# A change to a kernel

A Trainium2 kernel in raw Bass. Each change is traced through the code before it is run; then its result is given, and at the end why.

## The inputs

From the reference program:

~~~python
D_MODEL = 1024
BATCH = 1
SEQ = 256
DEPTH = 1
DEC_BATCH = 8
DEC_SEQ = 8
PAST_LEN = 2048
PAGE_SIZE = 128
LRU_WIDTH = D_MODEL
LRU_HEADS = 16
LRU_BLOCK = LRU_WIDTH // LRU_HEADS
LRU_C = 8.0
CONV_A_WIDTH = 4
SC_WIDTH = D_MODEL
CONV_B_WIDTH = 3
IN_WIDTH = 2 * LRU_WIDTH + 3 * SC_WIDTH + 2 * D_MODEL
N_EXPERTS = 32
TOP_K = 4
D_FF = D_MODEL
SWIGLU_LIMIT = 7.0
SWIGLU_ALPHA = 1.702
MOE_BLOCK = 128
LN_EPS = 1e-5
DEEPNORM_ALPHA = (2.0 * DEPTH) ** 0.25
DEEPNORM_BETA = (8.0 * DEPTH) ** -0.25
kernel_name = "hawk_shortconv_moe_deepnorm_step"
_drawn_inputs = setup_inputs
def setup_inputs(seed: int = 0) -> dict:
    key = jax.random.key(seed)
    ks = jax.random.split(key, 26)
    nrm = lambda k, shape, scale: scale * jax.random.normal(k, shape, jnp.float32)
    u = jax.random.uniform(ks[9], (DEPTH, LRU_WIDTH), jnp.float32, 0.9, 0.999)
    a0 = u ** (1.0 / LRU_C)
    lru_lambda = jnp.log(a0) - jnp.log1p(-a0)
    return {
        "x_prompt": nrm(ks[0], (BATCH, SEQ, D_MODEL), 1.0),
        "x_sample": nrm(ks[1], (DEC_BATCH, DEC_SEQ, D_MODEL), 1.0),
        "state_rglru_h": nrm(ks[2], (DEPTH, DEC_BATCH, LRU_WIDTH), 0.5),
        "state_rglru_conv": nrm(ks[3], (DEPTH, DEC_BATCH, CONV_A_WIDTH - 1, LRU_WIDTH), 1.0),
        "state_shortconv": nrm(ks[4], (DEPTH, DEC_BATCH, CONV_B_WIDTH - 1, SC_WIDTH), 1.0),
        "w_in": nrm(ks[5], (DEPTH, D_MODEL, IN_WIDTH), D_MODEL ** -0.5),
        "b_in": nrm(ks[6], (DEPTH, IN_WIDTH), 0.02),
        "conv_a_w": nrm(ks[7], (DEPTH, CONV_A_WIDTH, LRU_WIDTH), CONV_A_WIDTH ** -0.5),
        "conv_a_b": nrm(ks[8], (DEPTH, LRU_WIDTH), 0.02),
        "lru_wa": nrm(ks[10], (DEPTH, LRU_HEADS, LRU_BLOCK, LRU_BLOCK), LRU_BLOCK ** -0.5),
        "lru_ba": nrm(ks[11], (DEPTH, LRU_WIDTH), 0.02),
        "lru_wx": nrm(ks[12], (DEPTH, LRU_HEADS, LRU_BLOCK, LRU_BLOCK), LRU_BLOCK ** -0.5),
        "lru_bx": nrm(ks[13], (DEPTH, LRU_WIDTH), 0.02),
        "lru_lambda": lru_lambda,
        "conv_b_w": nrm(ks[14], (DEPTH, CONV_B_WIDTH, SC_WIDTH), CONV_B_WIDTH ** -0.5),
        "w_out": nrm(ks[15], (DEPTH, D_MODEL, D_MODEL), DEEPNORM_BETA * D_MODEL ** -0.5),
        "ln1_g": 1.0 + nrm(ks[16], (DEPTH, D_MODEL), 0.02),
        "ln1_b": nrm(ks[17], (DEPTH, D_MODEL), 0.02),
        "router_w": nrm(ks[18], (DEPTH, D_MODEL, N_EXPERTS), D_MODEL ** -0.5),
        "router_b": nrm(ks[19], (DEPTH, N_EXPERTS), 0.01),
        "w_gu": nrm(ks[20], (DEPTH, N_EXPERTS, D_MODEL, 2 * D_FF), D_MODEL ** -0.5),
        "b_gu": nrm(ks[21], (DEPTH, N_EXPERTS, 2 * D_FF), 0.02),
        "w_down": nrm(ks[22], (DEPTH, N_EXPERTS, D_FF, D_MODEL), DEEPNORM_BETA * D_FF ** -0.5),
        "b_down": nrm(ks[23], (DEPTH, N_EXPERTS, D_MODEL), 0.02),
        "ln2_g": 1.0 + nrm(ks[24], (DEPTH, D_MODEL), 0.02),
        "ln2_b": nrm(ks[25], (DEPTH, D_MODEL), 0.02),
    }
def setup_inputs(seed=0):
    import zlib
    import numpy as np
    out = dict(_drawn_inputs(seed))
    spreads = {}
    factors = {'lru_ba': 8.0,
     'lru_bx': 7.129,
     'router_b': 3.084,
     'b_gu': 8.0,
     'b_down': 6.379,
     'ln2_g': 2.85,
     'ln2_b': 2.807}
    for name, (base, spread) in spreads.items():
        noise = np.random.default_rng([zlib.crc32(name.encode()), seed]).standard_normal(out[name].shape)
        drawn = base * np.exp(spread * noise) if base else spread * noise
        out[name] = __import__('jax').numpy.asarray(drawn.astype(out[name].dtype))
    for name, factor in factors.items():
        out[name] = (out[name] * factor).astype(out[name].dtype)
    return out
~~~

## The kernel

This version passes the check below. Parts that the changes do not touch are left out, as marked.

~~~python
from contextlib import ExitStack
import concourse.bass as bass
from concourse import mybir
P = 128
D = 1024
KC = D // P
SEQ, DB, DS = 256, 8, 8
NS = DB * DS
T = SEQ + NS
TILES = [(0, P), (P, P), (2 * P, NS)]
IN_W = 7 * D
NP = 7 * KC
RING = 4
SLOTS, UNITS = 11, 6
HALVED = (0, 1, 2, 4, 10)
SLOT_OF = (2, 0, 1, 4, 3, 5, 6, 7, 8, 9, 10)
FREED, SPLIT = SLOTS, SLOTS + 4
WIDE = 4 * D
LOOP = 14
ALONE = (0, LOOP, LOOP + 2)
AHEAD, FIRST_X = 3, 3
NE, TOPK, FF = 32, 4, 1024
ROWS = 64
MAX_EXTRA = T * TOPK // ROWS
NB = (T + ROWS - 1) // ROWS
HALF = 512
ALPHA = 2.0 ** 0.25
EPS = 1e-5
LIMIT, SW_ALPHA = 7.0, 1.702
XA, GA, BG, CG, V, MA, MB = range(7)
ORDER = [XA, CG, V, GA, BG, MA, MB]
CAW, CAB, LBA, LBX, LAM, CBW, BIN = 0, 32, 40, 48, 56, 64, 88
NPRM = BIN + 7 * KC
ALU = mybir.AluOpType
ACT = mybir.ActivationFunctionType
AX_X = mybir.AxisListType.X
# ... lines 37 to 41 left out
XB, TB, CB = 2, 3, (4, 6, 4)
NEXT_LAST = ((1, 6), (0, 4), (2, 2))
LAST_SUMS = ((1, 6), (0, 4), (2, 0))
T_ORDER = (2, 0, 1)
XT_BANK = {2: 5, 0: 0, 1: 2}
LG_BANK = {2: 4, 0: 5, 1: 0}
EARLY = {4: 2, 5: 3, 6: 0, 7: 1}
PREV, LIST = LOOP - 1, 24
LOWEST, HIGHEST = -3.0e38, 3.0e38
class Chain:
    def __init__(self, eng, sem):
        self.eng, self.sem, self.n, self.off = eng, sem, 0, 0
    def __call__(self, ins):
        ins.then_inc(self.sem, 1)
        self.n += 1
        self.eng.wait_ge(self.sem, self.off + self.n)
def hybrid_layer(nc, x_prompt, x_sample, state_h, state_conv, state_sc, w_in, b_in, conv_a_w,
# ... lines 59 to 63 left out
    with ctx:
        def sb(name, shape, dt=F32):
            return ctx.enter_context(nc.sbuf_tensor(name, shape, dt))
        def sem(name):
            return ctx.enter_context(nc.semaphore(name))
        base = -(-nc.sbuf_base // 32) * 32
        size = (nc.sbuf_usable_end - base) // 32 * 32
        ctx.enter_context(nc.sbuf_tensor("arena", [P, size // 4], F32))
        slot = 4 * WIDE
        XT, X1 = SLOTS * slot, SLOTS * slot + 12 * D
        MID = X1 + 12 * D
        MID_SIZE = 10 * D
        at = [MID + MID_SIZE]
        def place(name, shape, offset, dt=F32):
            return nc.alloc_sbuf_tensor_at(name, shape, dt, offset=base + offset)
        def small_tile(name, shape, dt=F32):
            n = 4
            for d in shape[1:]:
                n *= d
            at[0] += -(-n // 32) * 32
            assert at[0] <= size, at[0] - size
            return place(name, shape, at[0] - -(-n // 32) * 32, dt)
        ring = place("ring", [P, 2 * SLOTS, WIDE // 2], 0)
        raw = place("raw", [P, RING, KC, P], 8 * slot)
        w_hi = place("w_hi", [P, RING, KC, P], 9 * slot, F32R)
        w_lo = place("w_lo", [P, RING, KC, P], 4 * slot, F32R)
        dsm = place("dsm", [P, 2 * D], 7 * slot + 8 * D)
        bias_raw = place("bias_raw", [P, 3 * HALF], 2 * slot)[:, :]
        dat = [0]
        def in_dsm(n):
            dat[0] += n
            assert dat[0] <= 2 * D
            return dsm[:, dat[0] - n:dat[0]]
# ... lines 97 to 109 left out
        st_rows = x1[:, 2, :]
        x_hi = place("x_hi", [P, KC, T], 6 * slot, F32R)
        x_lo = place("x_lo", [P, KC, T], 6 * slot + 10 * D, F32R)
        ln_b = place("ln_b", [P, D], 7 * slot)[:, :]
        ln_g = place("ln_g", [P, D], 7 * slot + 4 * D)[:, :]
# ... lines 115 to 141 left out
        PS = ctx.enter_context(nc.psum_tensor("PS", [P, 8, HALF], F32))
# ... lines 143 to 149 left out
        def halves(ap):
            return ap.rearrange("p (a n) -> p a n", a=2)
        def pr(t):
            return t[:, 0:SEQ]
        def sm(t):
            return t[:, SEQ:T].rearrange("p (b s) -> p b s", b=DB)
# ... lines 156 to 158 left out
        def y_rows(a, low):
            first = ROWS * (a ^ low)
            return ys[first:first + ROWS, a, :]
# ... lines 162 to 170 left out
        def route(n):
            rat[0] += n
            assert rat[0] <= D
            return x_tok[:, 2, rat[0] - n:rat[0]]
# ... lines 175 to 188 left out
        prm_in, st_in, wab_in, misc_in, ln_in = (sem(n) for n in
                                                 ("prm_in", "st_in", "wab_in", "misc_in", "ln_in"))
        raw_in = [sem(f"raw_in{j}") for j in range(RING)]
        hi_ok, lo_ok = sem("hi_ok"), sem("lo_ok")
        wout_in = [sem(f"wout_in{j}") for j in range(4)]
        bias_in, bias_hi, bias_ok = sem("bias_in"), sem("bias_hi"), sem("bias_ok")
# ... lines 195 to 199 left out
        x_turned, prm_turned, st_turned = sem("x_turned"), sem("prm_turned"), sem("st_turned")
        proj_done, proj_taken = sem("proj_done"), sem("proj_taken")
        gates_done, gates_taken = sem("gates_done"), sem("gates_taken")
        wcur_ok = sem("wcur_ok")
        prm_ok = sem("prm_ok")
        xa_free, cv_free, xc_ok, block_ok = sem("xa_free"), sem("cv_free"), sem("xc_ok"), sem("block_ok")
        t_ok, sq_ok = sem("t_ok"), sem("sq_ok")
        xlo_ok = sem("xlo_ok")
        wout_done, shifted = sem("wout_done"), sem("shifted")
        second_read, mix2hi_ok, mix2lo_ok = sem("second_read"), sem("mix2hi_ok"), sem("mix2lo_ok")
# ... lines 210 to 234 left out
        def out_rows(j):
            return ring[:, (4, 7, 16, 17)[j], :].rearrange("p (k n) -> p k n", k=2)
        HALF_K = KC // 2
# ... lines 238 to 241 left out
        def half_of(n, h):
            if n == 0:
                return ring[:, 5 + h, :]
            if n == 4 and h == 0:
                return x_tok[:, 0:2, :].rearrange("p a n -> p (a n)")
            return ring[:, 2 * SLOT_OF[n % SLOTS] + h, :]
        def rows_at(n):
            return [half_of(n, k // 2)[:, k % 2 * D:(k % 2 + 1) * D] for k in range(4)]
# ... lines 250 to 252 left out
        def mix_of(t, ks=slice(0, HALF_K)):
            return mixT[:, ks, t * P:(t + 1) * P]
# ... lines 255 to 257 left out
        def placed(n):
            e, u = n // UNITS, n % UNITS
            if e < NE - 2:
                return e, u
            n -= UNITS * (NE - 2)
            return (NE - 2 + n // 4, n % 4) if n < 8 else (NE - 2 + (n - 8) // 2, 4 + n % 2)
        def landed(n, it):
            twice = 2 if (n - UNITS * LOOP) % SLOTS < 2 * UNITS - SLOTS else 1
            return it * (16 * twice) + 16 * (n // SLOTS + 1 + (n % SLOTS in HALVED))
        def rows_in(i):
            return i + 1 if i < LOOP + 2 else i + 2
        @block.sync
        def _(sp):
            def load_piece(q):
                if q >= RING:
                    sp.wait_ge(lo_ok, q - RING + 1)
                col = ORDER[q % 7] * D + (q // 7) * P
                sp.dma_start(raw[:, q % RING], win_v[:, :, col:col + P]).then_inc(raw_in[q % RING], 16)
            def rows_of_unit(n, e):
                first, u = placed(n)
                e = ds(first if e is None else e, 1)
                if u < 4:
                    return 2, w_gu[0, e, 2 * u * P:2 * (u + 1) * P, :].rearrange("a (p j) n -> p (a j) n", j=2)
                u -= 4
                return 4, w_down[0, e, 4 * u * P:4 * (u + 1) * P, :].rearrange("a (p j) n -> p (a j) n", j=4)
            def load_unit(n, e=None):
                k, src = rows_of_unit(n, e)
                h = 2 * SLOT_OF[n % SLOTS]
                sp.dma_start(ring[:, h:h + 2, :].rearrange("p h (j n) -> p (h j) n", j=k // 2), src)\
                  .then_inc(unit_in[n % SLOTS], 16)
            def load_half(n, j):
                k, src = rows_of_unit(n, None)
                k //= 2
                return sp.dma_start(half_of(n, j).rearrange("p (j n) -> p j n", j=k), src[:, j * k:(j + 1) * k, :])
# ... lines 292 to 296 left out
            for src, n in ((conv_a_w, 32), (conv_a_b, 8), (lru_ba, 8), (lru_bx, 8), (lru_lambda, 8), (conv_b_w, 24)):
                v = src[0] if n > 8 else src
                sp.dma_start(vrows[rows:rows + n, 0, :], v.rearrange("a (c p) -> (a c) p", p=P)).then_inc(prm_in, 16)
                rows += n
# ... lines 301 to 306 left out
            sp.wait_ge(zero_ok, 1)
            for a, w in enumerate((lru_wa, lru_wx)):
                for j in range(2):
                    sp.dma_start(wab[64 * j:64 * j + 64, a, :, 64 * j:64 * j + 64],
# ... lines 311 to 320 left out
            def load_out(j):
                sp.dma_start(out_rows(j), wout_v[:, 2 * j:2 * j + 2, :]).then_inc(wout_in[j], 16)
            for q in range(7, NP):
                load_piece(q)
                if q % 4 == 3 and 7 <= q < 7 + 4 * (KC + 2):
                    k = (q - 7) // 4
                    if k < 4:
# ... lines 328 to 336 left out
            for j in range(2, 4):
                sp.wait_ge(lo_ok, NP - 6 + 2 * j)
                load_out(j)
            sp.wait_ge(proj_done, NP)
            sp.dma_start(ln_b, ln1_b[0:1, :].to_broadcast([P, D])).then_inc(ln_in, 16)
            load_unit(6)
# ... lines 343 to 361 left out
            for n in range(SLOTS, UNITS * (LOOP + 2)):
# ... lines 363 to 366 left out
                elif n == SPLIT:
                    load_half(n, 1).then_inc(unit_in[4], 16)
                else:
                    load_unit(n)
            sp.wait_ge(items_ok, 1)
            n_loop = sp.value_load(pairs[0:1, 0:1], min_val=1, max_val=1 + MAX_EXTRA // 2)
            n_more = sp.value_load(pairs[0:1, 1:2], min_val=0, max_val=MAX_EXTRA // 2)
            with sp.If(n_loop > 1):
                with sp.Fori(1, n_loop) as it:
                    for s in range(2):
                        e = sp.value_load(items[0:1, 0, ds(2 * it + (s + 1), 1)], min_val=0, max_val=NE - 1)
                        for u in range(UNITS):
                            j = UNITS * s + u
                            before = (j - SLOTS if j >= SLOTS else
                                      j - 2 * UNITS if j >= 2 * UNITS - SLOTS else j + SLOTS - 2 * UNITS)
                            sp.wait_ge(used, it * (2 * UNITS) + (UNITS * LOOP + before + 1))
                            load_unit(UNITS * LOOP + j, e)
# ... lines 384 to 387 left out
                sp.wait_ge(used, n_more * (2 * UNITS) + (n - SLOTS + 1))
                for h in range(2):
                    load_half(n, h).then_inc(last_in[n % 2 * 2 + h], 16)
            sp.wait_ge(used, n_more * (2 * UNITS) + (UNITS * NE - SLOTS + 1))
            sp.dma_start(ln2g, ln2_g[0:1, :].to_broadcast([P, D])).then_inc(ln2_in, 16)
            sp.dma_start(ln2b, ln2_b[0:1, :].to_broadcast([P, D])).then_inc(ln2_in, 16)
            for q, (t, _) in enumerate(LAST_SUMS):
                t0, n = TILES[t]
                sp.wait_ge(out_ok, q + 1)
                dst = y_prompt[0, t0:t0 + n, :] if t < 2 else y_sample.rearrange("b s d -> (b s) d")
                sp.dma_start(dst, x1[0:n, t, :]).then_inc(out_sem, 16)
            sp.wait_ge(out_sem, 48)
        @block.gpsimd
        def _(pool):
            pool.memset(ident[:, :], 0.0).then_inc(pool_own, 1)
            pool.memset(upper[:, :], 1.0).then_inc(pool_own, 1)
            pool.memset(ones[:, :], 1.0).then_inc(const_ok, 1)
            pool.wait_ge(pool_own, 2)
            pool.affine_select(out=ident[:, :], in_=ident[:, :], compare_op=ALU.not_equal, fill=1.0,
                               base=0, pattern=[[-1, P]], channel_multiplier=1).then_inc(const_ok, 1)
            pool.affine_select(out=upper[:, :], in_=upper[:, :], compare_op=ALU.is_gt, fill=0.0,
                               base=0, pattern=[[1, P]], channel_multiplier=-1).then_inc(const_ok, 1)
            pool.memset(wab, 0.0).then_inc(zero_ok, 1)
            pool.memset(rb[:, NE:], 0.0).then_inc(pad_ok, 1)
            pool.iota(iota, pattern=[[1, ROWS]], base=1, channel_multiplier=0,
                      allow_small_or_imprecise_dtypes=True).then_inc(const_ok, 1)
            pool.iota(row_no[:, :], pattern=[[0, 1]], base=0, channel_multiplier=1,
                      allow_small_or_imprecise_dtypes=True).then_inc(const_ok, 1)
        @block.scalar
        def _(act):
            def split_high(q):
                act.wait_ge(raw_in[q % RING], 16 * (q // RING + 1))
                if q >= RING:
                    act.wait_ge(proj_done, q - RING + 1)
                act.activation(w_hi[:, q % RING], raw[:, q % RING], ACT.Copy).then_inc(hi_ok, 1)
            act.dma_start(x_tok[0:NS, 2, :], x_sample.rearrange("b s d -> (b s) d")).then_inc(x_in[2], 16)
            for k in range(KC):
                if k == FIRST_X:
                    split_high(0)
                act.wait_ge(x_turned, k + 1)
                act.activation(x_hi[:, k, :], PS[:, k, 0:T], ACT.Copy).then_inc(proj_taken, 1)
            for q in range(1, AHEAD):
                split_high(q)
            act.wait_ge(prm_turned, 1)
            act.activation(prm, PS[:, 6, 0:NPRM], ACT.Copy).then_inc(gates_taken, 1)
            act.wait_ge(st_turned, 1)
            act.activation(stT, PS[:, 7, 0:KC * 48].rearrange("p (k r) -> p k r", k=KC), ACT.Copy)\
               .then_inc(gates_taken, 1)
            split_high(AHEAD)
            act.wait_ge(prm_ok, 1)
            act.activation(spt[:, 0, :], spt[:, 1, :], ACT.Exp, scale=-1.0).then_inc(prm_ok, 1)
            for q in range(NP):
                c, j = q // 7, q % 7
                m = ORDER[j]
                bias = prm[:, BIN + m * KC + c:BIN + m * KC + c + 1]
                if 0 < q < NP - AHEAD:
                    split_high(q + AHEAD)
                if q == 5:
                    act.wait_ge(prm_ok, 3)
                if q == 8:
                    act.wait_ge(bias_in, 128)
                    act.activation(bias4[:, :, :].rearrange("p b n -> p (b n)"), bias_raw, ACT.Copy)\
                       .then_inc(bias_hi, 1)
                if j == 3 and c in EARLY:
                    k = EARLY[c]
                    act.wait_ge(wout_in[k // 2], 16)
                    act.activation(out_hi[:, k, :], out_rows(k // 2)[:, k % 2, :], ACT.Copy).then_inc(outhi_ok, 1)
                if j == 4 and c == KC - 1:
                    act.wait_ge(wcur_ok, KC)
                    act.wait_ge(block_ok, HALF_K + 1)
                    for t in range(2):
                        act.activation(mix_s[:, t, 0], mix_of(t), ACT.Copy).then_inc(mixhi_ok, 1)
                act.wait_ge(proj_done, q + 1)
                ps = PS[:, j % 6, 0:T]
                if m == XA:
                    act.wait_ge(xa_free, c + 1)
                    act.activation(xa_p[:, 3:259], pr(ps), ACT.Identity, bias=bias)
                    act.activation(xa_s[:, :, 3:11], sm(ps), ACT.Identity, bias=bias).then_inc(proj_taken, 1)
                elif m in (CG, V, BG):
                    if m == CG:
                        act.wait_ge(block_ok, c + 1)
                    act.activation({CG: cgt, V: vt, BG: bgt}[m], ps, ACT.Identity, bias=bias).then_inc(proj_taken, 1)
                elif m == GA:
                    act.activation(gel, ps, ACT.Gelu_apprx_tanh, bias=bias).then_inc(proj_taken, 1)
                else:
                    dst, o = (tma, c) if m == MA else (tmb, KC + c)
                    act.activation(dst, ps, ACT.Tanh, bias=bhalf[:, o:o + 1], scale=0.5).then_inc(proj_taken, 1)
                if j == 6:
                    act.wait_ge(gates_done, 2 * c + 2)
                    act.activation(ti, PS[:, 7, 0:T], ACT.Tanh, bias=ghalf[:, KC + c:KC + c + 1], scale=0.5)\
                       .then_inc(gates_taken, 1)
                    act.activation(tr, PS[:, 6, 0:T], ACT.Tanh, bias=ghalf[:, c:c + 1], scale=0.5)\
                       .then_inc(gates_taken, 1)
                    act.wait_ge(gates_taken, 2 * c + 4)
                    act.activation(tr, tr, ACT.Tanh, bias=sp2[:, c:c + 1], scale=sp2[:, c:c + 1]).then_inc(t_ok, 1)
                    act.wait_ge(t_ok, c + 1)
                    act.activation(sq, tr, ACT.Sqrt).then_inc(sq_ok, 1)
            def turned(q):
                t0, n = TILES[T_ORDER[q]]
                act.wait_ge(x1_turned, q + 1)
                b = XT_BANK[T_ORDER[q]]
                if n == P:
                    src = PS[:, b:b + 2, :].rearrange("p a (k m) -> p (a k) m", m=P)
                else:
                    src = PS[:, b, :].rearrange("p (k m) -> p k m", m=n)
                act.activation(xT[:, :, t0:t0 + n], src, ACT.Copy).then_inc(x1T_ok, 1)
            for k in range(HALF_K):
                act.wait_ge(wout_in[2 + k // 2], 16)
                act.activation(out2_hi[:, k, :], out_rows(2 + k // 2)[:, k % 2, :], ACT.Copy).then_inc(out2hi_ok, 1)
            act.wait_ge(block_ok, KC + 1)
            for t in range(2):
                act.activation(mix2_hi[:, t], mix_of(t, slice(HALF_K, KC)), ACT.Copy).then_inc(mix2hi_ok, 1)
            act.wait_ge(wout_done, 1)
            act.activation(x1[0:NS, 2, HALF:D], PS[64:64 + NS, 4, :], ACT.Copy).then_inc(shifted, 1)
            for q, t in enumerate(T_ORDER):
                n = TILES[t][1]
                act.wait_ge(var_ok, q + 1)
                act.activation(mv[0:n, t, 3:4], mv[0:n, t, 2:3], ACT.Sqrt).then_inc(std_ok, 1)
                if q == 1:
                    turned(0)
            turned(1)
            t0, n = TILES[T_ORDER[2]]
            for h in range(2):
                act.wait_ge(x1_turned, 3 + h)
                act.activation(xT[:, 4 * h:4 * h + 4, t0:t0 + n],
                               PS[:, XT_BANK[T_ORDER[2]] + h, :].rearrange("p (k m) -> p k m", m=n), ACT.Copy)\
                   .then_inc(x1T_ok, 1)
            act.wait_ge(so_turned, 1)
            act.activation(so_rows.rearrange("r (a n) -> r a n", a=2), PS[0:54, 6:8, :], ACT.Copy)\
               .then_inc(so_ok, 1)
            act.wait_ge(top_ok, 3)
            act.activation(ek, ek, ACT.Exp).then_inc(exp_ok, 1)
            def take_xg(count):
                act.wait_ge(xg_done, count)
                act.activation(xg_sb, PS[:, XB, :], ACT.Copy).then_inc(xg_ok, 1)
            def take_xgT(count):
                act.wait_ge(tx_done, count)
                act.activation(xgT_f, PS[:, TB, :], ACT.Copy).then_inc(xgT_ok, 1)
            take_xg(1)
            take_xgT(1)
            act.wait_ge(pos_turned, 1)
            act.activation(posT4[:, :], PS[:, 6, 0:T], ACT.Copy).then_inc(posT_ok, 1)
            act.wait_ge(so_ok, 1)
            row = 0
            for dst, n in ((h_prompt[0], 1), (h_sample[0], 8), (conv_prompt[0, 0], 3),
                           (conv_sample[0].rearrange("b j d -> (b j) d"), 24), (sc_prompt[0, 0], 2),
                           (sc_sample[0].rearrange("b j d -> (b j) d"), 16)):
                act.dma_start(dst, so_rows[row:row + n, :]).then_inc(so_out, 16)
                row += n
            def one_expert(i, it):
                act.wait_ge(gm_ok, 2 * it + (i + 1))
                act.activation(th, gm, ACT.Tanh, scale=SW_ALPHA / 2).then_inc(th_ok, 1)
                if i + 1 < NE:
                    take_xg(2 * it + (rows_in(i) + 1))
                act.wait_ge(ht_done, 2 * it + (i + 1))
                act.activation(hT_f, PS[:, TB, :], ACT.Copy, scale=0.5).then_inc(hT_ok, 1)
                if i + 1 < NE:
                    take_xgT(2 * it + (rows_in(i) + 1))
                act.wait_ge(used, 2 * UNITS * it + UNITS * (i + 1))
                for a in range(2):
                    act.activation(y_rows(a, 0), PS[64 * a:64 * a + 64, XB, :], ACT.Copy).then_inc(yhi_ok, 1)
# ... lines 549 to 565 left out
            act.activation(hT_f, PS[:, TB, :], ACT.Copy, scale=0.5).then_inc(hT_ok, 1)
            take_xgT(twice + rows_in(i))
            act.wait_ge(gm_ok, twice + (i + 1))
            act.activation(th_last, gm, ACT.Tanh, scale=SW_ALPHA / 2).then_inc(th_ok, 1)
            act.wait_ge(ht_done, twice + (i + 1))
            act.activation(th_last, PS[:, TB, :], ACT.Copy, scale=0.5).then_inc(hT_ok, 1)
            for missing, bank in ((2, XB), (0, 1)):
                act.wait_ge(used, 2 * UNITS * n_more + (UNITS * NE - missing))
                for a in range(2):
                    act.activation(y_rows(a, 0), PS[64 * a:64 * a + 64, bank, :], ACT.Copy).then_inc(yhi_ok, 1)
            for q, (t, _) in enumerate(LAST_SUMS):
                n = TILES[t][1]
                act.wait_ge(sum_ok, q + 1)
                act.activation(mean[0:n, t:t + 1], total[0:n, t:t + 1], ACT.Copy, scale=-1.0 / D).then_inc(mean_ok, 1)
                act.wait_ge(mean_ok, q + 1)
                act.activation(squares[0:n, :], y_acc[0:n, t, :], ACT.Square, bias=mean[0:n, t:t + 1],
                               accum_out=square[0:n, t:t + 1]).then_inc(square_ok, 1)
            act.wait_ge(spread2_ok, 1)
            act.activation(root, spread, ACT.Sqrt).then_inc(root_ok, 1)
            act.wait_ge(so_out, 96)
        @block.tensor
        def _(pe):
            mm = pe.matmul
            def keep_warm(n, bank):
                for _ in range(n):
                    mm(PS[:, bank, :], ones_r[:, :], bias4[:, 0, :], start=True, stop=True)
            def keep_busy(n, bank):
                for _ in range(n):
                    mm(PS[:, bank, 0:P], ones[:, :], ones[:, :], start=True, stop=True)
            pe.wait_ge(const_ok, 1)
            keep_busy(12, 7)
            pe.wait_ge(const_ok, 5)
            def turn_tokens(t, k):
                t0, n = TILES[t]
                return pe.transpose(PS[:, k, t0:t0 + n], x_tok[0:n, t, k * P:(k + 1) * P], ident[0:n, 0:n])
            pe.wait_ge(x_in[0], 16)
            for k in range(KC):
                turn_tokens(0, k)
            pe.wait_ge(x_in[2], 16)
            pe.wait_ge(x_in[1], 16)
            for k in range(KC):
                turn_tokens(2, k)
                turn_tokens(1, k).then_inc(x_turned, 1)
            def turn_rows():
                pe.wait_ge(prm_in, 112)
                pe.transpose(PS[:, 6, 0:BIN], vrows[0:BIN, 0, :], ident[0:BIN, 0:BIN])
                pe.transpose(PS[:, 6, BIN:NPRM], vrows[0:7 * KC, 1, :], ident[0:7 * KC, 0:7 * KC])\
                  .then_inc(prm_turned, 1)
                pe.wait_ge(st_in, 48)
                for k in range(KC):
                    last = pe.transpose(PS[:, 7, k * 48:(k + 1) * 48], st_rows[0:48, k * P:(k + 1) * P],
                                        ident[0:48, 0:48])
                last.then_inc(st_turned, 1)
            for q in range(NP):
                c, j = q // 7, q % 7
                pe.wait_ge(lo_ok, q + 1)
                if q > 0:
                    pe.wait_ge(proj_taken, 7 * c + {0: 8, 6: 9}.get(j, j + 2))
                for k in range(KC):
                    if q == 0:
                        pe.wait_ge(xlo_ok, k + 1)
                    for n, (w, x) in enumerate(((w_hi, x_hi), (w_hi, x_lo), (w_lo, x_hi))):
                        last = mm(PS[:, j % 6, 0:T], w[:, q % RING, k, :], x[:, k, :],
                                  start=(k == 0 and n == 0), stop=(k == KC - 1 and n == 2))
                last.then_inc(proj_done, 1)
                if q == 0:
                    turn_rows()
                if j == 6:
                    pe.wait_ge(wcur_ok, c + 1)
                    pe.wait_ge(xc_ok, c + 1)
                    pe.wait_ge(gates_taken, 2 * c + 2)
                    for a in range(2):
                        mm(PS[:, 6 + a, 0:T], wcur[:, a, :], xc, start=True, stop=True).then_inc(gates_done, 1)
            pe.wait_ge(proj_taken, KC + 7 * KC)
            def project(k):
                t0, n = TILES[2]
                for a in range(2):
                    last = mm(PS[64 * a:64 * a + n, 4, :], mixT[:, k, t0:t0 + n],
                              out_rows(k // 2)[:, k % 2, a * HALF:(a + 1) * HALF], start=(k == 0), stop=(k == KC - 1))
                return last
            def project_split(t, a, second, ks=range(HALF_K)):
                cols = slice(a * HALF, (a + 1) * HALF)
                for k in ks:
                    if second:
                        pe.wait_ge(out2lo_ok, k + 1)
                        x_hi2, x_lo2 = mix2_hi[:, t, k, :], mix2_lo[:, HALF_K + k, t * P:(t + 1) * P]
                        w_hi2, w_lo2 = out2_hi[:, k, cols], out2_lo[:, k, cols]
                    else:
                        x_hi2, x_lo2 = mix_s[:, t, 0, k, :], mix_s[:, t, 1, k, :]
                        w_hi2, w_lo2 = out_hi[:, k, cols], out_lo[:, k, cols]
                    for n, (x, w) in enumerate(((x_hi2, w_hi2), (x_lo2, w_hi2), (x_hi2, w_lo2))):
                        last = mm(PS[:, 2 * t + a, :], x, w, start=(not second and k == 0 and n == 0),
                                  stop=(second and k == HALF_K - 1 and n == 2))
                return last
            for k in range(KC - 1):
                pe.wait_ge(block_ok, k + 2)
                pe.wait_ge(wout_in[k // 2], 16)
                last = project(k)
                if k == HALF_K - 1:
                    last.then_inc(first_read, 1)
            last.then_inc(second_read, 1)
            pe.wait_ge(outlo_ok, 2 * HALF_K)
            pe.wait_ge(mixlo_ok, 2)
            for a in range(2):
                project_split(0, a, False)
            pe.wait_ge(block_ok, KC + 1)
            project(KC - 1).then_inc(wout_done, 1)
            pe.wait_ge(mix2lo_ok, 2)
            for a in range(2):
                project_split(0, a, True).then_inc(wout_done, 1)
            for ks in (range(2), range(2, HALF_K)):
                for a in range(2):
                    last = project_split(1, a, False, ks)
                last.then_inc(first_free, 1)
            for a in range(2):
                project_split(1, a, True).then_inc(wout_done, 1)
            def turn_x1(q, half=None):
                n = TILES[T_ORDER[q]][1]
                pe.wait_ge(x1_ok, q + 1 + (half or 0))
                for k in range(KC) if half is None else range(4 * half, 4 * half + 4):
                    b = XT_BANK[T_ORDER[q]] + (k * n) // HALF
                    o = (k * n) % HALF
                    last = pe.transpose(PS[:, b, o:o + n], x1[0:n, T_ORDER[q], k * P:(k + 1) * P], ident[0:n, 0:n])
                last.then_inc(x1_turned, 1)
            def logits(q):
                t = T_ORDER[q]
                t0, n = TILES[t]
                out = PS[0:n, LG_BANK[t], t * NE:(t + 2) * NE]
                mm(out, ones[0:1, 0:n], rb[0:1, :], start=True, stop=False)
                pe.wait_ge(x1T_ok, q + 1)
                for k in range(KC):
                    if q == 2 and k == KC // 2:
                        pe.wait_ge(x1T_ok, q + 2)
                    blocks = min(2, KC - k)
                    last = mm(out[:, 0:blocks * NE], xT[:, k, t0:t0 + n],
                              rw[:, k:k + blocks, :].rearrange("p a e -> p (a e)"), start=False, stop=(k == KC - 1))
                return last
# ... lines 703 to 718 left out
            pe.wait_ge(mask_ok, 1)
            mm(PS[:, 5, 0:3 * NE], upper_r[:, :], mask[:, :, :].rearrange("p t e -> p (t e)"), start=True, stop=False)
            mm(PS[:, 5, NE:3 * NE], ones_r[:, :], mask[:, 0:2, :].rearrange("p t e -> p (t e)"),
               start=False, stop=False)
            mm(PS[:, 5, 2 * NE:3 * NE], ones_r[:, :], mask[:, 0, :], start=False, stop=True).then_inc(rank_done, 1)
            for t in range(3):
                last = mm(PS[:, 4, 3 * NE:4 * NE], ones_r[:, :], mask[:, t, :], start=(t == 0), stop=(t == 2))
            last.then_inc(cnt_done, 1)
            keep_warm(3, 1)
            pe.wait_ge(so_ok, 1)
            def gather(count):
                pe.wait_ge(oh_ok, count)
                for t, (t0, n) in enumerate(TILES):
                    for a in range(2):
                        last = mm(PS[64 * a:64 * a + 64, XB, :], onehot[0:n, t, :],
                                  x1[0:n, t, a * HALF:(a + 1) * HALF], start=(t == 0), stop=(t == 2))
                last.then_inc(xg_done, 1)
            def turn_x(src, done):
                for v in range(2):
                    for j in range(2):
                        last = pe.transpose(PS[:, TB, (2 * v + j) * P:(2 * v + j + 1) * P],
                                            src[:, 2 * P * v + j:2 * P * (v + 1):2], ident[:, :])
                last.then_inc(done, 1)
            def turn_h(src, done):
                for j in range(4):
                    last = pe.transpose(PS[:, TB, j * P:(j + 1) * P], src[:, j:HALF:4], ident[:, :])
                last.then_inc(done, 1)
            def combine(t, par, bank):
                t0, n = TILES[t]
                for a in range(2):
                    last = mm(PS[0:n, bank + a, :], onehotT[:, par, t0:t0 + n], ys[:, a, :], start=True, stop=True)
                last.then_inc(c_done, 1)
            gather(1)
            def turn_tables():
                pe.wait_ge(pos_ok, 1)
                for t, (t0, n) in enumerate(TILES):
                    last = pe.transpose(PS[:, 6, t0:t0 + n], pos4[0:n, t], ident[0:n, 0:n])
                last.then_inc(pos_turned, 1)
                pe.wait_ge(tab_ok, 1)
                for a in range(2):
                    last = mm(PS[0:1, 5, 128 + a * NE:128 + (a + 1) * NE], tabc[:, a:a + 1], ident[:, 0:NE],
                              start=True, stop=True)
                last.then_inc(tab_done, 1)
            def unit(n, it):
                pe.wait_ge(unit_in[n % SLOTS], landed(n, it))
                if n == FREED:
                    pe.wait_ge(freed_in, 16)
                if n == SPLIT:
                    pe.wait_ge(split_in, 16)
                return rows_at(n)
            def chosen(par):
                return esel4[:, par].rearrange("p a r -> p (a r)")
            def add_bias(par):
                for b in range(2):
                    mm(PS[:, b, :], chosen(par), bias4[:, b, :], start=True, stop=False)
            def add_down_bias(par, bank):
                mm(PS[:, bank, :], chosen(par), bias4[:, 2, :], start=True, stop=False)
            def one_expert(i, it):
                s, n = i % 2, UNITS * i
                def sum_up(t):
                    combine(t, 1 - s, CB[t])
# ... lines 780 to 786 left out
                for u in range(4):
                    if i == 0 and u == 2:
                        turn_tables()
                    w = unit(n + u, it)
                    for j in range(2):
                        for b in range(2):
                            for a in range(2):
                                last = mm(PS[64 * a:64 * a + 64, b, :], xgT[:, 2 * (u % 2) + j, u // 2, :],
                                          w[2 * j + b][:, a * HALF:(a + 1) * HALF],
                                          start=False, stop=(u == 3 and j == 1))
                    last.then_inc(used, 1)
                if i == 0:
                    pe.wait_ge(posT_ok, 1)
                mm(PS[:, TB, 0:T], chosen(s), posT4[:, :], start=True, stop=True).then_inc(spread_done, 1)
                if i > 0:
                    pe.wait_ge(ylo_ok, 2 * it + i)
# ... lines 803 to 824 left out
                for u in range(2):
                    w = unit(n + 4 + u, it)
                    for j in range(4):
                        for a in range(2):
                            last = mm(PS[64 * a:64 * a + 64, XB, :], hT[:, j, u, :],
                                      w[j][:, a * HALF:(a + 1) * HALF],
                                      start=False, stop=(u == 1 and j == 3))
                    last.then_inc(used, 1)
            for i in range(LOOP):
# ... lines 834 to 846 left out
            def gate_up(n):
                for u in range(4):
                    w = unit(n + u, n_more)
                    for j in range(2):
                        for b in range(2):
                            for a in range(2):
                                last = mm(PS[64 * a:64 * a + 64, b, :], xgT[:, 2 * (u % 2) + j, u // 2, :],
                                          w[2 * j + b][:, a * HALF:(a + 1) * HALF],
                                          start=False, stop=(u == 3 and j == 1))
                    last.then_inc(used, 1)
            def spread(s):
                mm(PS[:, TB, 0:T], chosen(s), posT4[:, :], start=True, stop=True).then_inc(spread_done, 1)
            def down(w, h, u, rows, bank):
                for j in rows:
                    for a in range(2):
                        last = mm(PS[64 * a:64 * a + 64, bank, :], h[:, j, u, :],
                                  w[j][:, a * HALF:(a + 1) * HALF], start=False, stop=(u == 1 and j == 3))
                return last
            i, n, twice = NE - 1, UNITS * (NE - 2), 2 * n_more
# ... lines 866 to 894 left out
            for u in range(2):
                w = rows_at(n + 10 + u)
                for half in range(2):
                    pe.wait_ge(last_in[2 * u + half], 16)
                    last = down(w, hT_last, u, (2 * half, 2 * half + 1), 1)
                    if u == 0 and half == 1:
                        pe.wait_ge(ylo_ok, twice + i)
                        pe.wait_ge(c_taken, 6 * n_more + 3 * i)
                        for t, bank in NEXT_LAST:
                            combine(t, 0, bank)
                last.then_inc(used, 1)
            for q, (t, bank) in enumerate(LAST_SUMS):
                pe.wait_ge(c_taken, 6 * n_more + (3 * i + q + 1))
            for a in range(2):
                pe.wait_ge(ylo_ok, 2 * n_more + (NE + a))
                for t, bank in LAST_SUMS:
                    t0, n = TILES[t]
                    last = mm(PS[0:n, bank + a, :], onehotT[:, 1, t0:t0 + n], ys[:, a, :], start=True, stop=True)
                    if a == 1:
                        last.then_inc(c_done, 1)
        @block.vector
        def _(dve):
# ... lines 917 to 919 left out
            def split_low(q):
                dve.wait_ge(hi_ok, q + 1)
                dve.tensor_tensor(w_lo[:, q % RING], raw[:, q % RING], w_hi[:, q % RING].bitcast(F32),
                                  ALU.subtract).then_inc(lo_ok, 1)
            dve.wait_ge(const_ok, 3)
            dve.tensor_copy(upper_r[:, :], upper[:, :])
            dve.tensor_copy(ones_r[:, :], ones[:, :]).then_inc(consts_r, 1)
            for k in range(KC):
                if k == FIRST_X:
                    split_low(0)
                dve.wait_ge(proj_taken, k + 1)
                dve.tensor_tensor(x_lo[:, k, :], PS[:, k, 0:T], x_hi[:, k, :].bitcast(F32), ALU.subtract)\
                   .then_inc(xlo_ok, 1)
            for q in range(1, AHEAD):
                split_low(q)
            dve.wait_ge(gates_taken, 1)
# ... lines 936 to 941 left out
            link(dve.tensor_scalar(sp2, q, 0.0, None, ALU.max))
            split_low(AHEAD)
            dve.wait_ge(prm_ok, 2)
            link(dve.tensor_scalar(s1, ez, 2.0, None, ALU.add))
# ... lines 946 to 956 left out
            def par(col, c):
                return prm[:, ds(c + col, 1)]
            def stt(out, in0, scalar, in1, op0, op1):
                return dve.scalar_tensor_tensor(out=out, in0=in0, scalar=scalar, in1=in1, op0=op0, op1=op1)
            def bias_low(c, a):
                if c == 1:
                    dve.wait_ge(bias_hi, 1)
                rows = slice(64 * a + 32, 64 * a + 64)
                part = bias4[rows, c - 1, :]
                return dve.tensor_tensor(part, bias_raw[rows, (c - 1) * HALF:c * HALF], part.bitcast(F32), ALU.subtract)
            def out_low(c, h):
                k, cols = EARLY[c], slice(h * HALF, (h + 1) * HALF)
                dve.wait_ge(outhi_ok, c - 3)
                dve.tensor_tensor(out_lo[:, k, cols], out_rows(k // 2)[:, k % 2, cols],
                                  out_hi[:, k, cols].bitcast(F32), ALU.subtract).then_inc(outlo_ok, 1)
            def constants():
                dve.memset(items[0:1, :, :], 0.0).then_inc(zero_ok, 1)
                id4 = ident[:, :].rearrange("p (a h e) -> p a h e", a=2, h=2)
                dve.tensor_tensor(where4[:, :, :], id4[:, :, 0, :], id4[:, :, 1, :], ALU.add)
                link(dve.tensor_scalar(shift, iota[:, 0:NB + 1], -1.0, float(ROWS), ALU.add, ALU.mult))
                for a in range(2):
                    rows = slice(a * ROWS, (a + 1) * ROWS)
                    dve.tensor_scalar(row_at[rows, :], shift[rows, :], row_no[rows, 0:1], float(1 - a * ROWS),
                                      ALU.add, ALU.add)
                dve.wait_ge(zero_ok, 2)
                dve.tensor_copy(items[0:1, 0, 0:3], iota[0:1, PREV - 1:PREV + 2])
            dve.wait_ge(wab_in, 64)
            for c in range(KC):
                def ahead(j):
                    if 7 * c + j < NP:
                        split_low(7 * c + j)
                def taken(j):
                    dve.wait_ge(proj_taken, c * 7 + (KC + j))
                def state(lo, n):
                    return stT[:, ds(c, 1), lo:lo + n].rearrange("p a r -> p (a r)")
                def rows_of(lo, n):
                    return so[:, ds(c, 1), lo:lo + n].rearrange("p a r -> p (a r)")
                def by_seq(ap, j):
                    return ap.rearrange("p (b j) -> p b j", j=j)
# ... lines 996 to 1043 left out
                if 1 <= c <= 3:
                    last = bias_low(c, 1)
                    if c == 3:
                        last.then_inc(bias_ok, 1)
                if c in EARLY and c < KC - 1:
                    out_low(c, 1)
                ahead(10)
# ... lines 1051 to 1064 left out
            def statistics(t, n, src, h):
                link(dve.bn_stats(stat[0:n, t, h, :], src[:, h, :]))
            def normalise(t, n, src, count, g, b):
                link(dve.bn_aggr(mv[0:n, t, 0:2], stat[0:n, t, :, :]))
                dve.tensor_scalar(mv[0:n, t, 2:3], mv[0:n, t, 1:2], (4 if count < 3 else 1) * EPS, None, ALU.add)\
                   .then_inc(var_ok, 1)
                dve.wait_ge(var_ok, count + 1)
# ... lines 1072 to 1085 left out
            def out2_low(k):
                dve.wait_ge(out2hi_ok, k + 1)
                dve.tensor_tensor(out2_lo[:, k, :], out_rows(2 + k // 2)[:, k % 2, :], out2_hi[:, k, :].bitcast(F32),
                                  ALU.subtract).then_inc(out2lo_ok, 1)
# ... lines 1090 to 1099 left out
            dve.wait_ge(ln_in, 32)
            for q, t in enumerate(T_ORDER):
                n = TILES[t][1]
                if q == 2:
                    dve.memset(lg[:, 2, 0:NE], 0.0)
                    dve.memset(lg[:, :, NE:], LOWEST)
                for h in range(2):
                    dve.wait_ge(wout_done, {2: 1, 0: 2 + h, 1: 4 + h}[t])
                    cols = slice(h * HALF, (h + 1) * HALF)
                    if t == 2 and h == 1:
                        dve.wait_ge(shifted, 1)
                        mixed = x1[0:n, t, cols]
                    else:
                        mixed = PS[0:n, 2 * t + h, :]
                    link(stt(x1[0:n, t, cols], x_tok[0:n, t, cols], 2 * ALPHA, mixed, ALU.mult, ALU.add))
                    statistics(t, n, halves(x1[0:n, t, :]), h)
                normalise(t, n, halves(x1[0:n, t, :]), q, ln_g, ln_b).then_inc(x1_ok, 1)
            dve.wait_ge(x1_ok, 4)
            for q, t in enumerate(T_ORDER):
                n = TILES[t][1]
                dve.wait_ge(lg_done, q + 1)
# ... lines 1121 to 1130 left out
            def choose(par, e):
                return dve.tensor_copy(esel4[:, par], where4[:, :, ds(e, 1)].to_broadcast([P, 2, ROWS]))
# ... lines 1133 to 1137 left out
            def pick(par, e, b=None):
                for t in range(3):
                    if b is None:
                        last = dve.tensor_scalar(onehot[:, t, :], iota, posm[:, t, e:e + 1], None, ALU.is_equal)
                    else:
                        last = dve.tensor_scalar(onehot[:, t, :], iota, shift[:, ds(b, 1)], posm[:, t, ds(e, 1)],
                                                 ALU.add, ALU.is_equal)
                if par is not None:
                    last = choose(par, e)
                last.then_inc(oh_ok, 1)
# ... lines 1148 to 1178 left out
            def add(t, e, count, bank):
                n = TILES[t][1]
                dve.wait_ge(c_done, count - 3)
                return stt(halves(y_acc[0:n, t, :]), PS[0:n, bank:bank + 2, :], gate[0:n, t, ds(e, 1)],
                           halves(y_acc[0:n, t, :]), ALU.mult, ALU.add)
            def listed(i):
                return dve.value_load(items[0:1, 0, ds(i, 1)], min_val=0, max_val=NE - 1)
            def part(i):
                return dve.value_load(items[0:1, 1, ds(i, 1)], min_val=0, max_val=NB)
            def begin(t):
                n = TILES[t][1]
                return dve.tensor_scalar(y_acc[0:n, t, :], x1[0:n, t, :], ALPHA, None, ALU.mult)
            def low_part(count, bank=XB, halfway=False):
                for a in range(2):
                    dve.wait_ge(yhi_ok, count * 2 + (a - 1))
                    last = dve.tensor_tensor(y_rows(a, 1), PS[64 * a:64 * a + 64, bank, :], y_rows(a, 0).bitcast(F32),
                                             ALU.subtract)
                    if a == 1 or halfway:
                        last.then_inc(ylo_ok, 1)
            def one_expert(i, it, before, row, following):
                s = i % 2
                if i > 0 and i != LOOP + 2:
                    low_part(2 * it + i)
                if i + 1 < NE:
# ... lines 1203 to 1212 left out
                if i == 0:
                    dve.wait_ge(gate_ok, 1)
                    dve.wait_ge(items_ok, 1)
                    dve.wait_ge(used, 5)
                for q, t in enumerate((2, 1, 0)):
                    count = 6 * it + (3 * i + q + 1)
                    last = begin(t) if i == 0 else add(t, before, count, CB[t])
                    last.then_inc(c_taken, 1)
            for i in range(LOOP):
# ... lines 1222 to 1238 left out
            for i in range(LOOP + 2, NE - 2):
                one_expert(i, n_more, e_last if i == LOOP + 2 else i - 1, row_at[:, 0:1], (i + 1,))
            def activate(s, units, count, h):
                dve.wait_ge(used, 2 * UNITS * n_more + units)
                dve.tensor_scalar(gm, gm, LIMIT, None, ALU.min).then_inc(gm_ok, 1)
                link(dve.tensor_scalar(up, up, LIMIT, -LIMIT, ALU.min, ALU.max))
                dve.wait_ge(spread_done, count)
                dve.tensor_scalar(onehotT[:, s, :], PS[:, TB, 0:T], row_at[:, 0:1], None, ALU.is_equal)\
                   .then_inc(ohT_ok, 1)
                dve.wait_ge(th_ok, count)
                link(stt(h, h, 1.0, gm, ALU.add, ALU.mult))
                stt(h, up, 1.0, h, ALU.add, ALU.mult).then_inc(h_ok, 1)
# ... lines 1251 to 1254 left out
            activate(0, UNITS * (i - 1) + 4, twice + i, th)
            for q, t in enumerate((2, 1, 0)):
                add(t, i - 2, 6 * n_more + (3 * (i - 1) + q + 1), CB[t]).then_inc(c_taken, 1)
            activate(1, UNITS * (i - 1) + 8, twice + (i + 1), th_last)
            low_part(twice + i)
            for q, (t, bank) in enumerate(NEXT_LAST):
                add(t, i - 1, 6 * n_more + (3 * i + q + 1), bank).then_inc(c_taken, 1)
            low_part(twice + NE, 1, True)
            dve.memset(mv[NS:P, 2, :], 1.0)
            for q, (t, bank) in enumerate(LAST_SUMS):
                n = TILES[t][1]
                dve.wait_ge(c_done, 6 * n_more + (3 * (NE - 1) + q + 1))
# ... lines 1267 to 1269 left out
            dve.wait_ge(ln2_in, 32)
            for q, (t, _) in enumerate(LAST_SUMS):
                n = TILES[t][1]
                if q == 2:
# ... lines 1274 to 1283 left out
            link(dve.tensor_tensor(inverse, inverse, newton, ALU.mult))
            for q, (t, _) in enumerate(LAST_SUMS):
                n = TILES[t][1]
                stt(x1[0:n, t, :], x1[0:n, t, :], inverse[0:n, t:t + 1], ln2b[0:n, :], ALU.mult, ALU.add)\
                    .then_inc(out_ok, 1)
_INS = ["x_prompt", "x_sample", "state_rglru_h", "state_rglru_conv", "state_shortconv", "w_in", "b_in", "conv_a_w",
        "conv_a_b", "lru_wa", "lru_ba", "lru_wx", "lru_bx", "lru_lambda", "conv_b_w", "w_out", "ln1_g", "ln1_b",
        "router_w", "router_b", "w_gu", "b_gu", "w_down", "b_down", "ln2_g", "ln2_b"]
_OUTS = [(1, SEQ, D), (DB, DS, D), (1, 1, D), (1, 1, 3, D), (1, 1, 2, D), (1, DB, D), (1, DB, 3, D), (1, DB, 2, D)]
def kernel(**inputs):
# ... lines 1294 to 1299 left out
    for name in _INS:
        a = _np.ascontiguousarray(inputs[name])
        arrays[f"in_{name}"] = a
        args.append(nc.dram_tensor(f"in_{name}", a.shape, _mybir.dt.from_np(a.dtype), kind="ExternalInput").ap())
    for i, shape in enumerate(_OUTS):
        args.append(nc.dram_tensor(f"out_{i}", shape, _mybir.dt.float32, kind="ExternalOutput").ap())
# ... lines 1306 to 1309 left out
~~~

## The check

Each version is built for the chip and then run in the instruction-level simulator with its race detector on. The run must end, and the outputs must be finite and agree with the reference within bounds. A version can fail by a data race, a semaphore race, a deadlock, NaN or inf, wrong values, a read of memory that it has not written, or a refusal by the build. The simulator fills memory that was never written with NaN and refuses most reads of bytes that still belong to an earlier tile.

## Change 1, to the kernel above

~~~diff
--- before.py
+++ after.py
@@ -440,7 +440,7 @@
                 c, j = q // 7, q % 7
                 m = ORDER[j]
                 bias = prm[:, BIN + m * KC + c:BIN + m * KC + c + 1]
-                if 0 < q < NP - AHEAD:
+                if 0 < q < NP - AHEAD and q != 6:
                     split_high(q + AHEAD)
                 if q == 5:
                     act.wait_ge(prm_ok, 3)
@@ -482,6 +482,8 @@
                     act.activation(tr, tr, ACT.Tanh, bias=sp2[:, c:c + 1], scale=sp2[:, c:c + 1]).then_inc(t_ok, 1)
                     act.wait_ge(t_ok, c + 1)
                     act.activation(sq, tr, ACT.Sqrt).then_inc(sq_ok, 1)
+                if q == 6:
+                    split_high(q + AHEAD)
             def turned(q):
                 t0, n = TILES[T_ORDER[q]]
                 act.wait_ge(x1_turned, q + 1)
@@ -618,15 +620,24 @@
                 last.then_inc(st_turned, 1)
             for q in range(NP):
                 c, j = q // 7, q % 7
-                pe.wait_ge(lo_ok, q + 1)
+                pe.wait_ge(hi_ok if q == 0 else lo_ok, q + 1)
                 if q > 0:
                     pe.wait_ge(proj_taken, 7 * c + {0: 8, 6: 9}.get(j, j + 2))
-                for k in range(KC):
-                    if q == 0:
-                        pe.wait_ge(xlo_ok, k + 1)
-                    for n, (w, x) in enumerate(((w_hi, x_hi), (w_hi, x_lo), (w_lo, x_hi))):
-                        last = mm(PS[:, j % 6, 0:T], w[:, q % RING, k, :], x[:, k, :],
-                                  start=(k == 0 and n == 0), stop=(k == KC - 1 and n == 2))
+                parts = (w_hi, x_hi), (w_hi, x_lo), (w_lo, x_hi)
+                if q == 0:
+                    for n, (w, x) in enumerate(parts):
+                        if n == 2:
+                            pe.wait_ge(lo_ok, 1)
+                        for k in range(KC):
+                            if n < 2:
+                                pe.wait_ge((proj_taken, xlo_ok)[n], k + 1)
+                            last = mm(PS[:, 0, 0:T], w[:, 0, k, :], x[:, k, :], start=(k == 0 and n == 0),
+                                      stop=(k == KC - 1 and n == 2))
+                else:
+                    for k in range(KC):
+                        for n, (w, x) in enumerate(parts):
+                            last = mm(PS[:, j % 6, 0:T], w[:, q % RING, k, :], x[:, k, :],
+                                      start=(k == 0 and n == 0), stop=(k == KC - 1 and n == 2))
                 last.then_inc(proj_done, 1)
                 if q == 0:
                     turn_rows()
~~~

### Trace

1. The hunks, in order.
 - Scalar queue, loop head: `split_high(q + AHEAD)` is skipped at q = 6. This concerns piece 9: `w_hi[:, 1]`, `raw_in[1]`, `hi_ok`.
 - Scalar queue, loop tail: `if q == 6: split_high(q + AHEAD)` comes after the gate tanh and sqrt of channel block 0.
 - Tensor queue, first wait: at q = 0 it becomes `hi_ok >= 1` instead of `lo_ok >= 1`.
 - Tensor queue, matmuls: at q = 0 the loops swap. Eight `w_hi·x_hi` matmuls run under `proj_taken >= k+1`, then eight `w_hi·x_lo` under `xlo_ok >= k+1`, then `lo_ok >= 1` and eight `w_lo·x_hi`. All write `PS[:, 0, 0:T]`. For q > 0 the order is as before.

2. Order of `hi_ok`. The scalar queue issues pieces 0, then 1 and 2, then 3, then 4 to 8 in q = 1..5. Piece 9 comes at the end of q = 6 and piece 10 at the start of q = 7. The order is still ascending, so `hi_ok` = p + 1 still names piece p. Piece 9 waits for `raw_in[1] >= 16*3` and `proj_done >= 6`. At the end of q = 6 the queue has already met `proj_done >= 7`, so slot 1 (last used by piece 5) is free.

3. Can the move of piece 9 deadlock? `split_low(9)` needs `hi_ok >= 10`, which now follows `act.wait_ge(gates_done, 2 * c + 2)` with c = 0. The gate matmuls need `wcur_ok >= 1`, `xc_ok >= 1` and `gates_taken >= 2`. The last is met by the `prm` and `stT` copies. The lines placing `wcur_ok`, `xc_ok` and `ahead(9)` on the vector queue are among 996 to 1043, left out. A cycle arises only if `ahead(9)` precedes one of those two signals. What is printed is that `ahead(10)`, the last split of the block, already depended on the gates, since piece 10 is issued in q = 7. No printed line shows a cycle, so this stays an open, smaller risk.

4. Does the sync queue join such a cycle? Piece 9 is loaded after `lo_ok >= 6`, piece 10 after `lo_ok >= 7`, piece 13 after `lo_ok >= 10`. The load of piece 9 therefore does not need the split of piece 9, and no printed edge closes a loop.

5. Operands of the first pass at q = 0. `w_hi[:, 0]` is written by `split_high(0)`, issued when k == `FIRST_X` = 3, and `hi_ok` reaches 1 on its completion. `x_hi[:, k, :]` is written by the scalar copy whose increment is `proj_taken`. During this phase that semaphore has only these eight increments, from one queue, so `proj_taken >= k+1` means columns 0..k are written. The operands of the first pass are covered.

6. Operands of the second and third passes. `x_lo[:, k, :]` is covered by `xlo_ok >= k+1`. `w_lo[:, 0]` is covered by `lo_ok >= 1`. The accumulation flags give one start at k = 0, n = 0 and one stop at the last matmul. No other group opens in bank 0 meanwhile, so the 24 terms add to the same sum in another order. This closes with no wrong value of its own.

7. What did bank 0 hold before that start matmul? The token transposes wrote `PS[:, k, t0:t0 + n]`, so `PS[:, 0, 0:320]` holds the transposed x for k = 0. It has two readers: the scalar copy to `x_hi[:, 0, :]`, and the vector line `dve.tensor_tensor(x_lo[:, k, :], PS[:, k, 0:T], x_hi[:, k, :].bitcast(F32), ALU.subtract)`, which increments `xlo_ok`. Is the second reader finished before the tensor engine overwrites the bank?

8. In the old code the first matmul came after `lo_ok >= 1` and `xlo_ok >= 1`, and the latter is the completion of exactly that subtract. In the new code the waits before it are `hi_ok >= 1` and `proj_taken >= 1`. Both are incremented by the scalar engine.
 - `proj_taken` = 1 is also what releases the subtract: `dve.wait_ge(proj_taken, k + 1)` with k = 0. The same event frees reader and writer.
 - `hi_ok` = 1 follows `split_high(0)`. That waits only for `raw_in[0]`, as q = 0 skips the `proj_done` wait. The scalar copies before it wait only for `x_turned`. Nothing there waits for the vector engine.

9. Could an earlier tensor wait carry the order? Before q = 0 there are `const_ok`, `x_in[0]`, `x_in[2]` and `x_in[1]`. `const_ok` is raised to 5 by the pool queue, and the `x_in` waits await x loads. None can follow the subtract, which itself needs x turned by the tensor engine. The first `xlo_ok` wait comes at n = 1, after all eight matmuls of the first pass have written bank 0. The old protection is gone and nothing replaces it.

10. What the hazard is. The subtract reads `PS[:, 0, 0:320]` while the matmul writes `PS[:, 0, 0:320]`: same bytes, same bank, all four quadrants. The Trainium skill's PSUM page says a tensor write and a vector read on one bank and quadrant at once raise `PSUM_COLLISION`, and the engines need a semaphore between them. In typical timing the subtract may finish while the scalar engine is still on k = 1, 2 and the weight split. That is luck of timing, since no edge enforces it, for instance if the vector queue is still in `upper_r` and `ones_r` copies. If it ran late, `x_lo` for k = 0 would be taken from a partial product.

11. Other banks. Banks 1 to 5 are first overwritten at q = 1..5, after the `xlo_ok >= 8` wait at n = 1, k = 7. Banks 6 and 7 are overwritten by `turn_rows`, also after it. They stay safe, so the unordered pair is confined to bank 0.

12. Weighing. The dropped order between the vector read of bank 0 and the first matmul is present on every schedule and lies at the kernel's start. The possible cycle over piece 9 depends on lines left out and would come later. The forecast is a data race on PSUM bank 0, reported by the race detector at the first `w_hi·x_hi` matmul against the `x_lo` subtract for k = 0.

Verdict before the run: it fails with a data race (chance of passing: 6 in 100).

### Result

The version failed with a data race.

~~~text
PsumBankConflict: PSUM bank conflict (core 0): PE WRITE(PS) and the earlier DVE READ(PS) both use PSUM bank 0, partitions 0-31, and nothing orders them: the earlier instruction is DVE instruction #5 and engine PE is only synchronized with DVE instructions through #0.
Prior Instruction I-6823 : DVE TensorTensor wait:S[proj_taken]>=1 out=[dt.float32r@x_lo_58_set:[[2560, 128], [1, 320]]] in=[dt.float32@PS_set:[[4096, 128], [1, 320]], dt.float32@x_hi_57_set:[[2560, 128], [1, 320]]] op=AluOpType.subtract  update:S[xlo_ok]++1
Current Instruction I-1979 :  PE Matmult wait:S[proj_taken]>=1 out=[dt.float32@PS_set:[[4096, 128], [1, 320]]] in=[dt.float32r@x_hi_57_set:[[2560, 128], [1, 320]], dt.float32r@w_hi_51_set:[[4096, 128], [1, 128]]] start_tensor_calc=True stop_tensor_calc=False tile_size=(128, 128) tile_position=(0, 0) 
~~~

## Trying a fix

Steps 8 and 10 found this fault: the message's DVE instruction #5 is the `x_lo` subtract for k = 0, and I-1979 is the first matmul. The repair must put that one read before the bank's first write; `xlo_ok >= 1` does so and keeps the new pass order.

~~~diff
--- before.py
+++ after.py
@@ -626,4 +626,5 @@
                 parts = (w_hi, x_hi), (w_hi, x_lo), (w_lo, x_hi)
                 if q == 0:
+                    pe.wait_ge(xlo_ok, 1)
                     for n, (w, x) in enumerate(parts):
                         if n == 2:
~~~

The wait orders the only vector read of bank 0 before all 24 matmuls; banks 1 to 7 are still first rewritten after `xlo_ok >= 8`. It adds no cycle, since that subtract needs only `const_ok`, turned x and the scalar copy. The remaining risk is the move of piece 9: if `ahead(9)` stood before `xc_ok` or `wcur_ok` in the left-out vector lines, a deadlock would now show. That order is unlikely, so a pass is expected. Chance of passing: 91 in 100.

The patched version passed the check.

The run confirms that the wait cures the fault, though the patched version was not run on a chip. The forecast's "the only vector read of bank 0" is too wide: `mixed = PS[0:n, 2 * t + h, :]` also reads it later. Its "needs only" leaves out whatever stands in lines 917 to 919, and `ahead(9)` was a guess at left-out lines. The patch gives up only the overlap with the k = 0 subtract. The move of piece 9 was not tested alone.

## Why change 1 failed

The deciding rule is the one on the Trainium skill's PSUM page: a tensor write and a vector read of one bank and quadrant must be ordered by a semaphore, because the hardware does not arbitrate. Before the change, `pe.wait_ge(xlo_ok, k + 1)` at k = 0 gave that order. A run on a chip can go wrong when the subtract runs late, by a collision error or a wrong `x_lo`. The copies for k = 1 and 2 and the weight split make an overlap less likely (not run).

The trace in hindsight. The forecast before the first run was right, and for the real cause. Steps 7 to 9 decided it, and they hold: bank 0's second reader, the shared release by `proj_taken`, and no earlier tensor wait that follows the subtract.

Step 3 left a possible cycle over piece 9 open, resting on left-out vector lines. The patched version keeps that move and ran to its end, so in the simulator there is no such cycle. Step 11's claim that only bank 0 is exposed agrees with the one-line repair, which passed.

To carry over. When a matmul's waits are relaxed to start sooner, check not only who writes its operands but also every other engine that may still read its output PSUM bank in the quadrants that it writes. The new waits must place the first write after the completion of each such read, directly or through a chain of other waits.
